# A change to a kernel

A Trainium2 kernel in raw Bass. Each change is traced through the code before it is run; then its result is given, and at the end why.

## The inputs

From the reference program:

~~~python
D_MODEL = 1024
BATCH = 1
SEQ = 256
DEPTH = 2
GMLP_GROUPS = 8
GMLP_GROUP_DIM = 64
GMLP_WIDTH = GMLP_GROUPS * GMLP_GROUP_DIM
CHUNK = 128
MLA_HEADS = 8
QK_NOPE_DIM = 64
QK_ROPE_DIM = 32
V_HEAD_DIM = 64
Q_LORA_RANK = 384
KV_LORA_RANK = 256
QK_HEAD_DIM = QK_NOPE_DIM + QK_ROPE_DIM
MLA_WIDTH = MLA_HEADS * V_HEAD_DIM
ROPE_THETA = 10000.0
Q_BLOCK = 128
IN_SPLITS = (
    GMLP_WIDTH,
    2 * GMLP_WIDTH,
    2 * GMLP_WIDTH + Q_LORA_RANK,
    2 * GMLP_WIDTH + Q_LORA_RANK + KV_LORA_RANK,
    2 * GMLP_WIDTH + Q_LORA_RANK + KV_LORA_RANK + QK_ROPE_DIM,
    2 * GMLP_WIDTH + Q_LORA_RANK + KV_LORA_RANK + QK_ROPE_DIM + D_MODEL,
)
IN_TOTAL = 2 * GMLP_WIDTH + Q_LORA_RANK + KV_LORA_RANK + QK_ROPE_DIM + 2 * D_MODEL
DENSE_FF = 2752
N_EXPERTS = 8
TOP_K = 2
EXPERT_FF = 3584
MOE_BLOCK = 128
N_DENSE = (DEPTH + 1) // 2
N_MOE = DEPTH // 2
EPS = 1e-6
kernel_name = "hybrid_gmlp_mla_moe_block"
_drawn_inputs = setup_inputs
def setup_inputs(seed: int = 0) -> dict:
    key = jax.random.key(seed)
    ks = iter(jax.random.split(key, 32))
    L, D = DEPTH, D_MODEL
    def nrm(shape, scale):
        return jax.random.normal(next(ks), shape, jnp.float32) * scale
    return {
        "x": nrm((BATCH, SEQ, D), 1.0),
        "c": nrm((BATCH, D), 1.0),
        "positions": jnp.broadcast_to(jnp.arange(SEQ, dtype=jnp.int32)[None, :], (BATCH, SEQ)),
        "ada_w": nrm((L, D, 6 * D), D ** -0.5),
        "ada_b": nrm((L, 6 * D), 0.02),
        "norm_mix_pre": 1.0 + nrm((L, D), 0.05),
        "norm_mix_post": 1.0 + nrm((L, D), 0.05),
        "norm_ffn_pre": 1.0 + nrm((L, D), 0.05),
        "norm_ffn_post": 1.0 + nrm((L, D), 0.05),
        "w_in": nrm((L, D, IN_TOTAL), D ** -0.5),
        "gmlp_ln_g": 1.0 + nrm((L, GMLP_WIDTH), 0.05),
        "gmlp_ln_b": nrm((L, GMLP_WIDTH), 0.02),
        "gmlp_ws": nrm((L, GMLP_GROUPS, CHUNK, CHUNK), CHUNK ** -0.5),
        "gmlp_bs": 1.0 + nrm((L, GMLP_GROUPS, CHUNK), 0.02),
        "mla_q_norm": 1.0 + nrm((L, Q_LORA_RANK), 0.05),
        "mla_w_uq": nrm((L, Q_LORA_RANK, MLA_HEADS * QK_HEAD_DIM), Q_LORA_RANK ** -0.5),
        "mla_kv_norm": 1.0 + nrm((L, KV_LORA_RANK), 0.05),
        "mla_w_ukv": nrm((L, KV_LORA_RANK, MLA_HEADS * (QK_NOPE_DIM + V_HEAD_DIM)), KV_LORA_RANK ** -0.5),
        "w_branch_a": nrm((L, GMLP_WIDTH, D), GMLP_WIDTH ** -0.5),
        "w_branch_b": nrm((L, MLA_WIDTH, D), MLA_WIDTH ** -0.5),
        "w_out": nrm((L, D, D), D ** -0.5),
        "ffn_w_gate": nrm((N_DENSE, D, DENSE_FF), D ** -0.5),
        "ffn_w_up": nrm((N_DENSE, D, DENSE_FF), D ** -0.5),
        "ffn_w_down": nrm((N_DENSE, DENSE_FF, D), DENSE_FF ** -0.5),
        "moe_router": nrm((N_MOE, D, N_EXPERTS), D ** -0.5),
        "moe_router_bias": nrm((N_MOE, N_EXPERTS), 0.01),
        "moe_w1": nrm((N_MOE, N_EXPERTS, D, EXPERT_FF), D ** -0.5),
        "moe_w3": nrm((N_MOE, N_EXPERTS, D, EXPERT_FF), D ** -0.5),
        "moe_w2": nrm((N_MOE, N_EXPERTS, EXPERT_FF, D), EXPERT_FF ** -0.5),
    }
def setup_inputs(seed=0):
    import zlib
    import numpy as np
    out = dict(_drawn_inputs(seed))
    spreads = {}
    factors = {'mla_q_norm': 5.888, 'gmlp_ln_b': 2.67}
    for name, (base, spread) in spreads.items():
        noise = np.random.default_rng([zlib.crc32(name.encode()), seed]).standard_normal(out[name].shape)
        drawn = base * np.exp(spread * noise) if base else spread * noise
        out[name] = __import__('jax').numpy.asarray(drawn.astype(out[name].dtype))
    for name, factor in factors.items():
        out[name] = (out[name] * factor).astype(out[name].dtype)
    return out
~~~

## The kernel

This version passes the check below. Parts that the changes do not touch are left out, as marked.

~~~python
from contextlib import ExitStack
import numpy as np
import concourse.bass as bass
from concourse import mybir
P = 128
D = 1024
SEQ = 256
T = SEQ // P
K = D // P
L = 2
GROUPS, GDIM = 8, 64
GW = GROUPS * GDIM
HEADS, NOPE, ROPE, VD = 8, 64, 32, 64
QKD = NOPE + ROPE
QR, KVR = 384, 256
QC, KC = QR // P, KVR // P
# ... lines 17 to 23 left out
EXPERTS = 8
FF_EXP = 3584
GRP = 512
NG = FF_EXP // GRP
SPARE = 3
ITEMS = EXPERTS + SPARE
CH = 2048
NRAW, NSPLIT = 6, 3
PER_ITEM = 6 * NG
# ... lines 33 to 45 left out
COL_QN = COL_NORM + L * 2 * K
COL_KVN = COL_QN + L * QC
# ... lines 48 to 68 left out
WEIGHTS = mixer_chunks(0) + ffn_chunks() + mixer_chunks(1)
CHUNK = {name: s for s, (name, _, _, _) in enumerate(WEIGHTS)}
NW = len(WEIGHTS)
# ... lines 72 to 77 left out
def stream():
    out = [("ada", a, q) for a in range(len(ADA_FIRST)) for q in range(4)]
    for s in range(NW):
        for a, (_, _, at) in enumerate(ADA_AT):
            if at <= s < at + 4:
                out.append(("ada", len(ADA_FIRST) + a, s - at))
        out.append(("w", s, 0))
    return out
STREAM = stream()
RAW_OF = {(kind, n, q): r for r, (kind, n, q) in enumerate(STREAM)}
NR = len(STREAM)
def ada_sums():
    out = []
    for a, (_, v, at) in enumerate(ADA_AT, len(ADA_FIRST)):
        for half in range(2 if v in (G_M, G_F) else 1):
# ... lines 93 to 107 stand in the diff
            return ctx.enter_context(nc.sbuf_tensor(name, shape, dt))
        def sem(name):
            return ctx.enter_context(nc.semaphore(name))
        raw = sb("raw", [P, NRAW, CH])
        hi = sb("hi", [P, NSPLIT, CH], f32r)
        lo = sb("lo", [P, NSPLIT, CH], f32r)
        x = sb("x_tok", [P, T, D])
        r2 = sb("r2", [P, T * D])
        r3 = sb("r3", [P, T * (HEADS + 1) * QKD + T * HEADS * QKD])
        r4 = sb("r4", [P, 4 * 512])
        r5 = sb("r5", [P, T * HEADS * VD])
        r6 = sb("r6", [P, 2 * HEADS * SEQ])
        r7 = sb("r7", [P, D])
        gate_m = sb("gate_m", [P, D])
        acc = sb("ada_acc", [P, D])
        hTh, hTl = (sb(n, [P, K, SEQ], f32r) for n in ("hT_hi", "hT_lo"))
        bTh, bTl = (sb(n, [P, K, SEQ], f32r) for n in ("bT_hi", "bT_lo"))
        cols = sb("cols", [P, COLS])
        silu_c = sb("silu_c", [P, K])
        AB = sb("scale_shift", [P, 2 * L, 2, K])
        ident = sb("ident", [P, P])
        ones = sb("ones", [P, P])
        before = sb("before", [P, P])
# ... lines 131 to 137 left out
        small = sb("small", [P, 4])
# ... lines 139 to 148 left out
        ps = ctx.enter_context(nc.psum_tensor("ps", [P, 8, 512], f32))
# ... lines 150 to 166 left out
        y_exp = r6[:, 0:T * D].rearrange("p (t d) -> p t d", t=T)
# ... lines 168 to 170 left out
        def col(at, n=1):
# ... lines 172 to 174 left out
        raw_full = [sem(f"raw_full{i}") for i in range(NRAW)]
        hi_done = sem("hi_done")
        raw_done = sem("raw_done")
        used = sem("used")
# ... lines 179 to 199 left out
        m_pos, m_gath, m_xf, m_xh, m_x = (sem(n) for n in ("m_pos", "m_gath", "m_xf", "m_xh", "m_x"))
        m_gt, m_gtc, m_silu, m_hb, m_t, m_hh, m_h = (sem(n) for n in ("m_gt", "m_gtc", "m_silu", "m_hb", "m_t", "m_hh", "m_h"))
        m_yc, m_sc, m_acc = sem("m_yc"), sem("m_sc"), sem("m_acc")
# ... lines 203 to 208 left out
        def _(sp):
            sp.dma_start(cols[:, :], A["cols"]).then_inc(consts_in, 16)
            sp.dma_start(x[:, :, :], A["x"].rearrange("b (t p) d -> p (b t) d", p=P)).then_inc(x_in, 16)
            for r, (kind, n, q) in enumerate(STREAM):
                if r >= NRAW:
                    sp.wait_ge(raw_done, r - NRAW + 1)
                if kind == "ada":
                    l, v = ADA[n]
                    src, e = A["w_ada"][l, v, q], CH
                else:
# ... lines 219 to 242 stand in the diff
            sp.wait_ge(out_done, 16 * T)
        @block.gpsimd
        def _(pool):
            pool.dma_start(pos_i[:, :], A["positions"]).then_inc(small_in, 16)
            pool.dma_start(rb[:, :], A["router_bias"].to_broadcast([P, EXPERTS])).then_inc(small_in, 16)
            def load_ws(l):
                pool.dma_start(r7[:, :], A["ws"][l]).then_inc(ws_in, 16)
            def load_ln(l):
                pool.dma_start(ln_g, A["ln_g"][l:l + 1].to_broadcast([P, GW])).then_inc(ln_in, 16)
                pool.dma_start(ln_b, A["ln_b"][l:l + 1].to_broadcast([P, GW])).then_inc(ln_in, 16)
            def load_post(dst, name, l, s):
                pool.dma_start(dst[:, :], A[name][l:l + 1].to_broadcast([P, D])).then_inc(s, 16)
# ... lines 255 to 261 left out
            pool.memset(ident[:, :], 0.0).then_inc(p_step, 1)
# ... lines 263 to 270 left out
            pool.iota(eidx_i[:, :], pattern=[[1, EXPERTS]], base=0, channel_multiplier=0).then_inc(p_step, 1)
# ... lines 272 to 278 left out
            pool.affine_select(out=lt_mask[:, :, :], in_=lt_mask[:, :, :], compare_op=ALU.is_gt, fill=0.0, base=0,
                               pattern=[[1, EXPERTS], [-1, EXPERTS]], channel_multiplier=0).then_inc(pool_setup, 1)
# ... lines 281 to 294 left out
        def _(act):
            done = [0]
            def hi_part(s):
                r = RAW_OF["w", s, 0]
                e = WEIGHTS[s][3]
                act.wait_ge(raw_full[r % NRAW], 16 * (r // NRAW + 1))
                if s >= NSPLIT:
                    act.wait_ge(used, s - NSPLIT + 1)
                act.activation(hi[:, s % NSPLIT, 0:e], raw[:, r % NRAW, 0:e], ACT.Copy).then_inc(hi_done, 1)
# ... lines 304 to 307 left out
            def need(name):
                act.wait_ge(used, CHUNK[name] + 1)
# ... lines 310 to 314 left out
            def h_hi(n):
                for b in range(4):
                    act.wait_ge(hf_ready, 4 * n + b + 1)
                    act.activation(hTh[:, 2 * b:2 * b + 2, :], hf[:, 2 * b:2 * b + 2, :], ACT.Copy).then_inc(hth_ready, 1)
            act.wait_ge(consts_in, 16)
            act.activation(cact[:, :], cols[:, COL_C:COL_C + K], ACT.Silu).then_inc(cact_ready, 1)
# ... lines 321 to 323 left out
            def mixer(l):
# ... lines 325 to 329 left out
                for t in range(T):
                    act.activation(lat[:, t, 0:QR], ps[:, 4 + t, 0:QR], ACT.Copy).then_inc(lat_copied, 1)
                upto(f"m{l}.kr1")
                need(f"m{l}.kr1")
                for t in range(T):
                    bank = [6, 0][t]
                    act.activation(lat[:, t, QR:QR + KVR], ps[:, bank, 0:KVR], ACT.Copy)
                    act.activation(qk[:, t, HEADS, NOPE:QKD], ps[:, bank, KVR:KVR + ROPE], ACT.Copy).then_inc(lat_copied, 1)
# ... lines 338 to 342 left out
                for kk in range(LATC):
                    act.wait_ge(latT_full, 3 * l + kk // 2 + 1)
                    at = COL_QN + l * QC + kk if kk < QC else COL_KVN + l * KC + kk - QC
                    act.activation(bTh[:, kk, :], ps[:, [5, 6, 0][kk // 2], (kk % 2) * SEQ:(kk % 2 + 1) * SEQ],
                                   ACT.Identity, scale=col(at)).then_inc(latTh_ready, 1)
# ... lines 348 to 352 left out
                for h in range(2):
                    upto(f"m{l}.uq{h}")
                    need(f"m{l}.uq{h}")
                    for t in range(T):
                        act.activation(qk[:, t, 4 * h:4 * h + 4, :],
                                       ps[:, [5, 6, 0, 1][2 * h + t], 0:QR].rearrange("p (h d) -> p h d", h=4),
                                       ACT.Copy).then_inc(attn_copied, 1)
                upto(f"m{l}.ukv")
                need(f"m{l}.ukv")
                for t in range(T):
                    act.activation(k_tok[:, t, :, 0:NOPE], ps[:, 2 + t, :].rearrange("p (h d) -> p h d", h=HEADS),
                                   ACT.Copy).then_inc(attn_copied, 1)
                for t in range(T):
                    act.activation(v_tok[:, t, :], ps[:, 4 + t, :], ACT.Copy).then_inc(attn_copied, 1)
                for j in range(4):
                    act.wait_ge(qT_full, 4 * l + j + 1)
                    act.activation(qT[:, 2 * j:2 * j + 2, :],
                                   ps[0:QKD, [6, 0, 1, 2][j], :].rearrange("p (h s) -> p h s", h=2),
                                   ACT.Copy).then_inc(qT_copied, 1)
# ... lines 372 to 379 left out
                def copy_pT(u):
# ... lines 381 to 383 left out
                    act.activation(pT[:, u % 4, :], ps[:, 1 + u, :], ACT.Copy).then_inc(pT_copied, 1)
# ... lines 385 to 387 left out
                for i in range(2 * T):
                    t = i % T
                    act.wait_ge(brT_full, 4 * l + i + 1)
                    act.activation(bTh[:, 4 * (i // T):4 * (i // T) + 4, t * P:(t + 1) * P],
                                   ps[:, [4, 5, 6, 0][i], :].rearrange("p (c s) -> p c s", c=4),
                                   ACT.Copy).then_inc(brTh_ready, 1)
# ... lines 394 to 403 left out
                for h in range(2):
                    act.activation(hTh[:, 4 * h:4 * h + 4, :], merged[:, 4 * h:4 * h + 4, :], ACT.Copy).then_inc(mth_ready, 1)
                upto(f"m{l}.wo3")
                need(f"m{l}.wo3")
                for t in range(T):
                    act.activation(y_sb[:, t, :].rearrange("p (c s) -> p c s", c=2), ps[:, 2 * t:2 * t + 2, :], ACT.Copy).then_inc(y_copied, 1)
                root(T)
            def ffn():
# ... lines 412 to 414 left out
                for j in range(FG):
                    upto(f"fu{j}")
                    need(f"fu{j}")
                    for i in (2 * j, 2 * j + 1):
                        if i >= 4:
                            act.wait_ge(hb_ready, i - 3)
                        act.activation(r4[:, (i % 4) * SEQ:(i % 4 + 1) * SEQ], ps[:, i % 3, 0:SEQ], ACT.Silu).then_inc(silu_done, 1)
                    for i in (2 * j, 2 * j + 1):
                        act.wait_ge(hb_done, i + 1)
                        if i >= K:
                            act.wait_ge(used, CHUNK[f"fd{(i - K) // 2}"] + 1)
                        act.activation(bTh[:, i % K, :], r4[:, (i % 4) * SEQ:(i % 4 + 1) * SEQ], ACT.Copy).then_inc(hbh_ready, 1)
                upto(f"fd{FG - 1}")
                need(f"fd{FG - 1}")
                for t in range(T):
                    act.activation(y_sb[:, t, :].rearrange("p (c s) -> p c s", c=2), ps[:, 3 + 2 * t:5 + 2 * t, :], ACT.Copy).then_inc(y_copied, 1)
                root(T)
            mixer(0)
            ffn()
            mixer(1)
            root(T)
# ... lines 436 to 495 stand in the diff
            steps = [0]
            def link(ins):
                steps[0] += 1
                ins.then_inc(v_step, 1)
                dve.wait_ge(v_step, steps[0])
            done, sums, gates = [0], [0], [0]
            def ada_quarter(a, q):
                l, v = ADA[a]
                r = RAW_OF["ada", a, q]
                dve.wait_ge(raw_full[r % NRAW], 16 * (r // NRAW + 1))
                if q == 0 and a:
                    dve.wait_ge(ada_full, sum(2 if ADA[b][1] in (G_M, G_F) else 1 for b in range(a)))
                for kk in range(2):
                    w = raw[:, r % NRAW, kk * D:(kk + 1) * D]
# ... lines 510 to 516 left out
                m.then_inc(raw_done, 1)
                dve.wait_ge(raw_done, r + 1)
# ... lines 519 to 525 left out
            def ada_use(a, half):
# ... lines 527 to 530 left out
                if v in (G_M, G_F):
# ... lines 532 to 534 left out
                    dve.tensor_tensor(g, ps[:, 7, :], g, ALU.mult).then_inc(ada_used, 1)
# ... lines 536 to 539 left out
                dve.tensor_tensor(what, ps[:, 7, 0:K], bias, ALU.add).then_inc(ada_used, 1)
# ... lines 541 to 543 left out
            def lo_part(s):
                r, e = RAW_OF["w", s, 0], WEIGHTS[s][3]
                dve.wait_ge(hi_done, s + 1)
                dve.tensor_tensor(lo[:, s % NSPLIT, 0:e], raw[:, r % NRAW, 0:e], hi[:, s % NSPLIT, 0:e].bitcast(f32),
                                  ALU.subtract).then_inc(raw_done, 1)
# ... lines 549 to 567 left out
            def h_part(n, first):
# ... lines 569 to 572 left out
                for t in range(T):
                    dve.tensor_scalar(xn[:, t, :], x[:, t, :], rstd[:, t:t + 1], None, ALU.mult).then_inc(xn_ready, 1)
# ... lines 575 to 582 left out
                def rest(b):
                    dve.wait_ge(hth_ready, 4 * n + b + 1)
                    dve.tensor_tensor(hTl[:, 2 * b:2 * b + 2, :], hf[:, 2 * b:2 * b + 2, :],
                                      hTh[:, 2 * b:2 * b + 2, :].bitcast(f32), ALU.subtract).then_inc(ht_ready, 1)
# ... lines 587 to 591 left out
            def post(n, y, gate):
# ... lines 593 to 600 left out
                for t in range(T):
                    dve.tensor_tensor(x[:, t, :], x[:, t, :], y[:, t, :], ALU.add).then_inc(x_done, 1)
# ... lines 603 to 635 left out
            def mixer(l):
# ... lines 637 to 650 left out
                for kk in range(LATC):
                    dve.wait_ge(latTh_ready, LATC * l + min(kk - kk % 2 + 2, LATC))
                    at = COL_QN + l * QC + kk if kk < QC else COL_KVN + l * KC + kk - QC
# ... lines 654 to 713 left out
                for t in range(T):
                    dve.wait_ge(p_ready, 6 * l + (2, 6)[t])
                    if t == 0:
                        src, dst = psum_p[:, 0:2, 0:4], rinv[:, 0, :].rearrange("p (a b) -> p a b", a=2)
                    else:
                        src, dst = psum_p[:, 2:6, 0:2], rinv[:, 1, :].rearrange("p (a b) -> p a b", a=4)
                    link(dve.reciprocal(dst, src))
                    dve.wait_ge(o_full, T * l + t + 1)
                    dve.tensor_tensor(o_tok[:, t, :].rearrange("p (h d) -> p h d", h=HEADS), ps[:, 2 + t, :].rearrange("p (h d) -> p h d", h=HEADS),
                                      rinv[:, t, :].unsqueeze(2).to_broadcast([P, HEADS, VD]), ALU.mult).then_inc(o_ready, 1)
                for i in range(2 * T):
# ... lines 725 to 727 left out
                    dve.tensor_tensor(bTl[:, dst[0], dst[1]], ps[:, [4, 5, 6, 0][i], :].rearrange("p (c s) -> p c s", c=4),
                                      bTh[:, dst[0], dst[1]].bitcast(f32), ALU.subtract).then_inc(brT_ready, 1)
                for j in range(4):
                    upto(f"m{l}.ab{j}")
                    dve.wait_ge(used, CHUNK[f"m{l}.ab{j}"] + 1)
                    for m_ in range(2):
# ... lines 734 to 737 left out
                        dve.tensor_tensor(merged[:, mm, :], sg[:, 0:SEQ], sg[:, SEQ:2 * SEQ], ALU.add).then_inc(mg_done, 1)
                for h in range(2):
                    dve.wait_ge(mth_ready, 2 * l + h + 1)
                    dve.tensor_tensor(hTl[:, 4 * h:4 * h + 4, :], merged[:, 4 * h:4 * h + 4, :],
                                      hTh[:, 4 * h:4 * h + 4, :].bitcast(f32), ALU.subtract).then_inc(mt_ready, 1)
# ... lines 743 to 745 left out
            def ffn():
                h_part(1, "fg0")
                for j in range(FG):
                    upto(f"fu{j}")
                    for i in (2 * j, 2 * j + 1):
                        a = r4[:, (i % 4) * SEQ:(i % 4 + 1) * SEQ]
                        dve.wait_ge(silu_done, i + 1)
                        dve.tensor_tensor(a, a, ps[:, i % 3, SEQ:2 * SEQ], ALU.mult).then_inc(hb_done, 1)
                    for i in (2 * j, 2 * j + 1):
                        dve.wait_ge(hbh_ready, i + 1)
                        dve.tensor_tensor(bTl[:, i % K, :], r4[:, (i % 4) * SEQ:(i % 4 + 1) * SEQ], bTh[:, i % K, :].bitcast(f32),
                                          ALU.subtract).then_inc(hb_ready, 1)
# ... lines 758 to 764 left out
            def route():
                E = EXPERTS
                at = [0]
# ... lines 768 to 778 left out
                ee, w2 = tile(E, E), tile(T, E)
# ... lines 780 to 803 left out
                for t in range(T):
                    slot = pos_tab[:, t, 0:E]
# ... lines 806 to 810 left out
                link(dve.tensor_tensor(ee, lt_mask[:, :, :], ov.unsqueeze(1).to_broadcast([P, E, E]), ALU.mult))
                link(dve.reduce_sum(orank, ee, AX))
                for j in range(SPARE):
                    link(dve.tensor_scalar(one, orank, float(j), None, ALU.is_equal))
                    link(dve.tensor_tensor(one, one, ov, ALU.mult))
                    link(dve.tensor_tensor(w2[:, 0, :], one, eidx[:, :], ALU.mult))
                    link(dve.reduce_sum(info_f[:, E + j:E + j + 1], w2[:, 0, :], AX))
                    for t in range(T):
                        link(dve.scalar_tensor_tensor(w2[:, t, :], pos_tab[:, t, 0:E], 1.0 - P, one, ALU.add, ALU.mult))
                    link(dve.reduce_sum(pos_tab[:, :, E + j:E + j + 1].rearrange("p t o -> p (t o)"), w2, AX))
                    link(dve.tensor_scalar(pos_tab[:, :, E + j], pos_tab[:, :, E + j], -1.0, None, ALU.add))
                    for t in range(T):
                        link(dve.tensor_tensor(w2[:, t, :], gate_tab[:, t, 0:E], one, ALU.mult))
                    link(dve.reduce_sum(gate_tab[:, :, E + j:E + j + 1].rearrange("p t o -> p (t o)"), w2, AX))
                dve.tensor_copy(info[:, :], info_f[:, :]).then_inc(route_ready, 1)
# ... lines 826 to 835 stand in the diff
                dve.tensor_copy(pg[:, 1, :], gate_tab[:, :, bass.ds(i, 1)].rearrange("p t o -> p (t o)")).then_inc(v_loop, 1)
                dve.wait_ge(v_loop, i + 1)
                for t in range(T):
                    dve.tensor_scalar(r4[:, t * P:(t + 1) * P], slots[:, :], pg[:, 0, t:t + 1], None, ALU.is_equal)
# ... lines 840 to 909 stand in the diff
            summed, gates = [0], [0]
            def three(o, wh, wl, mh, ml, first, last):
                pe.matmul(o, wh, mh, start=first, stop=False)
                pe.matmul(o, wh, ml, start=False, stop=False)
                return pe.matmul(o, wl, mh, start=False, stop=last)
            def ada_sum(a, half):
                l, v = ADA[a]
                if v in (G_M, G_F):
                    if half == 0:
                        gates[0] += 1
                    pe.wait_ge(ada_acc, gates[0])
                else:
                    pe.wait_ge(raw_done, RAW_OF["ada", a, 3] + 1)
# ... lines 923 to 931 left out
            def chunk(name):
                s = CHUNK[name]
                pe.wait_ge(raw_done, RAW_OF["w", s, 0] + 1)
                return hi[:, s % NSPLIT, :], lo[:, s % NSPLIT, :]
            def finish(name, m):
                m.then_inc(used, 1)
# ... lines 938 to 948 left out
            def by_token(name, l, width, banks):
                for h in range(2):
                    wh, wl = chunk(f"m{l}.{name}{h}")
# ... lines 952 to 961 left out
            def mixer(l):
# ... lines 963 to 976 left out
                for h in range(2):
                    wh, wl = chunk(f"m{l}.uq{h}")
# ... lines 979 to 986 left out
                wh, wl = chunk(f"m{l}.ukv")
# ... lines 988 to 1041 left out
                def weigh_v(t):
                    pe.wait_ge(pT_copied, 6 * l + (2, 6)[t])
                    for h in range(HEADS):
                        for kb in range(t + 1):
                            slot, c = (h // 4, h % 4) if t == 0 else ((2 + h // 2) % 4, (h % 2) * 2 + kb)
# ... lines 1047 to 1062 left out
                for j in range(4):
                    for half, name in enumerate((f"m{l}.ga{j}", f"m{l}.gb{j}")):
                        wh, wl = chunk(name)
# ... lines 1066 to 1073 left out
                    wh, wl = chunk(f"m{l}.ab{j}")
# ... lines 1075 to 1084 left out
                for j in range(4):
                    wh, wl = chunk(f"m{l}.wo{j}")
# ... lines 1087 to 1095 left out
            def ffn():
                h_turn(1)
                pe.wait_ge(ht_ready, 8)
                def down(j):
                    wh, wl = chunk(f"fd{j}")
                    pe.wait_ge(hb_ready, 2 * j + 2)
                    for t in range(T):
                        for half in range(2):
                            for i in (2 * j, 2 * j + 1):
                                rows = slice(LASTROW if i == FT - 1 else 0, P)
                                w = slice((i - 2 * j) * D + half * 512, (i - 2 * j) * D + (half + 1) * 512)
                                m = three(ps[:, 3 + 2 * t + half, :], bTh[rows, i % K, t * P:(t + 1) * P], bTl[rows, i % K, t * P:(t + 1) * P],
                                          wh[rows, w], wl[rows, w], i == 0, i == FT - 1)
                    finish(f"fd{j}", m)
                for j in range(FG):
                    for half, name in enumerate((f"fg{j}", f"fu{j}")):
                        wh, wl = chunk(name)
# ... lines 1113 to 1130 left out
            for t in range(T):
                for k in range(K):
                    m = pe.matmul(ps[:, 7, t * EXPERTS:(t + 1) * EXPERTS], hf[:, k, t * P:(t + 1) * P],
                                  col(COL_WR + k * EXPERTS, EXPERTS), start=(k == 0), stop=(k == K - 1))
            m.then_inc(router_full, 1)
            pe.wait_ge(sel_ready, 1)
            sel = r4[:, 2 * T * EXPERTS:3 * T * EXPERTS].rearrange("p (t e) -> p t e", t=T)
            for n, parts in enumerate((((before, 0),), ((ones, 0), (before, 1)), ((ones, 0), (ones, 1)))):
                for at, (w, t) in enumerate(parts):
                    m = pe.matmul(ps[:, 7, 32 + n * EXPERTS:32 + (n + 1) * EXPERTS], w[:, :], sel[:, t, :],
                                  start=(at == 0), stop=(at == len(parts) - 1))
            m.then_inc(count_full, 1)
            def gather(i, part):
                for kk in range(4):
                    k = 4 * part + kk
                    for t in range(T):
# ... lines 1147 to 1230 stand in the diff
    w = w.reshape(*lead, k // (kc * P), kc, P, n)
    return np.ascontiguousarray(np.swapaxes(w, -3, -2)).reshape(*lead, k // (kc * P), P, kc * n)
def cols_of(w, c):
    *lead, k, n = w.shape
    w = np.moveaxis(w.reshape(*lead, k // P, P, n // c, c), -2, -4)
    return np.ascontiguousarray(np.swapaxes(w, -3, -2)).reshape(*lead, n // c, P, k // P * c)
def channels(v):
    return np.moveaxis(v.reshape(*v.shape[:-1], v.shape[-1] // P, P), -1, 0).reshape(P, -1)
def lay_out(i):
    w_in = i["w_in"]
    u, v, cq, kr, ga, gb = np.split(w_in, np.cumsum([GW, GW, QR, KVR + ROPE, D]), axis=-1)
# ... lines 1242 to 1281 left out
~~~

## The check

Each version is built for the chip and then run in the instruction-level simulator with its race detector on. The run must end, and the outputs must be finite and agree with the reference within bounds. A version can fail by a data race, a semaphore race, a deadlock, NaN or inf, wrong values, a read of memory that it has not written, or a refusal by the build. The simulator fills memory that was never written with NaN and refuses most reads of bytes that still belong to an earlier tile.

## Change 1, to the kernel above

~~~diff
--- before.py
+++ after.py
@@ -93,15 +93,23 @@
             out.append((a, half, at + LAG_SUM * (1 + half), at + LAG_USE + LAG_SUM * half))
     return out
 SUMS = ada_sums()
-def item_chunks():
+def spot(kind, g, half=1, first=False):
+    if kind == "w2":
+        c = 6 * (g + 1) + 4 + half
+    else:
+        c = 6 * g + (0 if kind == "w1" else 2) + half
+    return c if first and c < 4 else c - 2
+def item_order(first):
     out = []
     for g in range(NG):
-        out += [("w1", g, 0), ("w1", g, 1), ("w3", g, 0), ("w3", g, 1)]
+        out += [(spot(kind, g, h, first), kind, g, h, False) for kind in ("w1", "w3") for h in range(2)]
         if g:
-            out += [("w2", g - 1, 0), ("w2", g - 1, 1)]
-    return out + [("w2", NG - 1, 0), ("w2", NG - 1, 1)]
-ITEM = item_chunks()
-AT = {key: p for p, key in enumerate(ITEM)}
+            out += [(spot("w2", g - 1, h), "w2", g - 1, h, False) for h in range(2)]
+        elif not first:
+            out += [(spot("w2", -1, h), "w2", NG - 1, h, True) for h in range(2)]
+    return out
+LAST = [(PER_ITEM - 2 + h, "w2", NG - 1, h, False) for h in range(2)]
+HS = [1024 + 512 * (g % 2 if g < NG - 1 else 2) for g in range(NG)]
 def build(nc, A, out):
     with ExitStack() as ctx:
         def sb(name, shape, dt=f32):
@@ -219,24 +227,25 @@
                     _, t, (a, b), e = WEIGHTS[n]
                     src = A[t][a, b]
                 sp.dma_start(raw[:, r % NRAW, 0:e], src).then_inc(raw_full[r % NRAW], 16)
-            def item_loads(i, expert, lo_p, hi_p):
-                for p in range(lo_p, hi_p):
-                    kind, g, half = ITEM[p % PER_ITEM]
-                    e = expert + p // PER_ITEM
-                    sp.wait_ge(raw_done, i * PER_ITEM + (NR + p - NRAW + 1))
+            def item_loads(i, chunks, expert):
+                for c, kind, g, half, before_ in chunks:
+                    sp.wait_ge(raw_done, i * PER_ITEM + (NR + c - NRAW + 1))
+                    e = expert - 1 if before_ else expert
                     src = A["moe_" + kind]
-                    src = src[bass.ds(e, 1), g, half, :, :].rearrange("e p n -> p (e n)") if not isinstance(e, int) \
-                        else src[e, g, half]
-                    slot = (NR + p) % NRAW
+                    src = src[e, g, half] if isinstance(e, int) else \
+                        src[bass.ds(e, 1), g, half, :, :].rearrange("e p n -> p (e n)")
+                    slot = (NR + c) % NRAW
                     sp.dma_start(raw[:, slot, :], src).then_inc(raw_full[slot], 16)
-            with sp.Fori(0, EXPERTS) as i:
-                item_loads(i, i, 0, PER_ITEM)
+            item_loads(0, item_order(True), 0)
+            with sp.Fori(1, EXPERTS) as i:
+                item_loads(i, item_order(False), i)
+            item_loads(EXPERTS - 1, LAST, EXPERTS - 1)
             sp.wait_ge(route_ready, 1)
             spare = sp.value_load(info[0:1, ITEMS:ITEMS + 1], min_val=0, max_val=SPARE)
             with sp.Fori(EXPERTS, ITEMS) as i:
                 with sp.If(i < spare + EXPERTS):
                     expert = sp.value_load(info[0:1, bass.ds(i, 1)], min_val=0, max_val=EXPERTS - 1)
-                    item_loads(i, expert, 0, PER_ITEM)
+                    item_loads(i, item_order(True) + LAST, expert)
             for t in range(T):
                 sp.wait_ge(x_done, 2 * L * T - T + 1 + t)
                 sp.dma_start(out[0, t * P:(t + 1) * P, :], x[:, t, :]).then_inc(out_done, 16)
@@ -436,60 +445,63 @@
             h_hi(3)
             act.wait_ge(ex_in, 1)
             act.activation(r4[:, 512:512 + T * EXPERTS], r4[:, 512:512 + T * EXPERTS], ACT.Exp).then_inc(ex_done, 1)
-            def item_hi(i, lo_p, hi_p):
-                for p in range(lo_p, hi_p):
-                    slot, s = (NR + p) % NRAW, (NW + p) % NSPLIT
-                    act.wait_ge(raw_full[slot], i * (16 * PER_ITEM // NRAW) + 16 * ((NR + p) // NRAW + 1))
-                    act.wait_ge(used, i * PER_ITEM + (NW + p - NSPLIT + 1))
+            def item_hi(i, lo_c, hi_c):
+                for c in range(lo_c, hi_c):
+                    slot, s = (NR + c) % NRAW, (NW + c) % NSPLIT
+                    act.wait_ge(raw_full[slot], i * (16 * PER_ITEM // NRAW) + 16 * ((NR + c) // NRAW + 1))
+                    act.wait_ge(used, i * PER_ITEM + (NW + c - NSPLIT + 1))
                     act.activation(hi[:, s, :], raw[:, slot, :], ACT.Copy).then_inc(hi_done, 1)
-            def gather_hi(i):
-                for h in range(2):
-                    act.wait_ge(m_xf, i * 2 + h + 1)
-                    act.activation(hTh[:, 4 * h:4 * h + 4, 0:P], r3[:, 512 * h:512 * h + 512].rearrange("p (k s) -> p k s", k=4),
-                                   ACT.Copy).then_inc(m_xh, 1)
-            def begin(i):
-                gather_hi(i)
-                item_hi(i, 0, 2)
-            def item(i, ahead):
-                at = [2]
-                def upto_p(p):
-                    p = min(p, PER_ITEM - 1 + (2 if ahead else 0))
-                    item_hi(i, at[0], p + 1)
-                    at[0] = max(at[0], p + 1)
-                def hidden_hi(g):
-                    act.wait_ge(m_t, i * NG + g + 1)
-                    act.activation(bTh[:, 0:4, 0:P], ps[:, 6, :].rearrange("p (c s) -> p c s", c=4), ACT.Copy).then_inc(m_hh, 1)
+            def gather_hi(i, par, h):
+                act.wait_ge(m_xf, i * 2 + h + 1)
+                act.activation(hTh[:, 4 * h:4 * h + 4, par * P:(par + 1) * P],
+                               r3[:, 512 * h:512 * h + 512].rearrange("p (k s) -> p k s", k=4), ACT.Copy).then_inc(m_xh, 1)
+            def hidden_hi(i, g):
+                act.wait_ge(m_t, i * NG + g + 1)
+                act.activation(bTh[:, 0:4, 0:P], ps[:, 6, :].rearrange("p (c s) -> p c s", c=4), ACT.Copy).then_inc(m_hh, 1)
+            def copy_y(i):
+                act.wait_ge(used, i * PER_ITEM + (NW + spot("w2", NG - 1) + 1))
+                act.activation(r5[:, :].rearrange("p (c s) -> p c s", c=2), ps[:, 4:6, :], ACT.Copy).then_inc(m_yc, 1)
+            def item(i, par, first, ahead):
+                if first:
+                    for h in range(2):
+                        gather_hi(i, par, h)
+                    item_hi(i, 0, 2)
+                at = [2 if first else 0]
+                def upto_c(c):
+                    item_hi(i, at[0], c + 1)
+                    at[0] = max(at[0], c + 1)
                 for g in range(NG):
-                    p = AT["w1", g, 1]
-                    upto_p(p + 2)
-                    act.wait_ge(used, i * PER_ITEM + (NW + p + 1))
-                    act.activation(r3[:, 1024 + 512 * (g % 2):1536 + 512 * (g % 2)], ps[:, g % 2, :], ACT.Silu).then_inc(m_silu, 1)
-                    if g == 0:
+                    c = spot("w1", g, 1, first)
+                    upto_c(c + 2)
+                    if g == 1 and not first:
+                        copy_y(i - 1)
+                    act.wait_ge(used, i * PER_ITEM + (NW + c + 1))
+                    act.activation(r3[:, HS[g]:HS[g] + GRP], ps[:, g % 2, :], ACT.Silu).then_inc(m_silu, 1)
+                    if g:
+                        hidden_hi(i, g - 1)
+                    elif not first:
+                        hidden_hi(i - 1, NG - 1)
+                    if g == 3:
                         act.wait_ge(m_gt, i + 1)
-                        act.activation(raw_gt(), ps[:, 7, 0:SEQ], ACT.Copy).then_inc(m_gtc, 1)
-                    else:
-                        hidden_hi(g - 1)
-                upto_p(AT["w2", NG - 2, 1] + 2)
-                if ahead:
-                    gather_hi(i + 1)
-                    upto_p(AT["w2", NG - 2, 1] + 3)
-                hidden_hi(NG - 1)
-                act.wait_ge(used, i * PER_ITEM + (NW + PER_ITEM))
-                act.activation(r5[:, :].rearrange("p (c s) -> p c s", c=2), ps[:, 4:6, :], ACT.Copy).then_inc(m_yc, 1)
-                if ahead:
-                    upto_p(PER_ITEM + 1)
-            def raw_gt():
-                return r4[:, 512:512 + SEQ]
-            begin(0)
-            with act.Fori(0, EXPERTS - 1) as i:
-                item(i, True)
-            item(EXPERTS - 1, False)
+                        act.activation(r4[:, 512:512 + SEQ], ps[:, 7, 0:SEQ], ACT.Copy).then_inc(m_gtc, 1)
+                    if ahead and g >= NG - 2:
+                        gather_hi(i + 1, 1 - par, g - (NG - 2))
+                upto_c(PER_ITEM - 1)
+            def drain(i):
+                hidden_hi(i, NG - 1)
+                copy_y(i)
+            item(0, 0, True, True)
+            with act.Fori(0, EXPERTS // 2 - 1) as j:
+                item(j * 2 + 1, 1, False, True)
+                item(j * 2 + 2, 0, False, True)
+            item(EXPERTS - 1, 1, False, False)
+            drain(EXPERTS - 1)
             act.wait_ge(route_ready, 1)
             spare = act.value_load(info[0:1, ITEMS:ITEMS + 1], min_val=0, max_val=SPARE)
             with act.Fori(EXPERTS, ITEMS) as i:
                 with act.If(i < spare + EXPERTS):
-                    begin(i)
-                    item(i, False)
+                    item(i, 0, True, False)
+                    drain(i)
             root(T)
         @block.vector
         def _(dve):
@@ -826,10 +838,10 @@
             route()
             dve.wait_ge(route_ready, 1)
             dve.memset(r6[:, 0:T * D], 0.0).then_inc(m_acc, 1)
-            def item_lo(i, lo_p, hi_p):
-                for p in range(lo_p, hi_p):
-                    slot, s = (NR + p) % NRAW, (NW + p) % NSPLIT
-                    dve.wait_ge(hi_done, i * PER_ITEM + (NW + p + 1))
+            def item_lo(i, lo_c, hi_c):
+                for c in range(lo_c, hi_c):
+                    slot, s = (NR + c) % NRAW, (NW + c) % NSPLIT
+                    dve.wait_ge(hi_done, i * PER_ITEM + (NW + c + 1))
                     dve.tensor_tensor(lo[:, s, :], raw[:, slot, :], hi[:, s, :].bitcast(f32), ALU.subtract).then_inc(raw_done, 1)
             def select(i):
                 dve.tensor_copy(pg[:, 0, :], pos_tab[:, :, bass.ds(i, 1)].rearrange("p t o -> p (t o)"))
@@ -840,70 +852,84 @@
                     m = dve.tensor_scalar(r4[:, 256 + t * P:256 + (t + 1) * P], slots[:, :], pg[:, 0, t:t + 1], pg[:, 1, t:t + 1],
                                           ALU.is_equal, ALU.mult)
                 m.then_inc(m_pos, 1)
-            def gathered(i):
-                for h in range(2):
-                    dve.wait_ge(m_gath, i * 2 + h + 1)
-                    for kk in range(4):
-                        k = 4 * h + kk
-                        m = dve.tensor_scalar(r3[:, k * P:(k + 1) * P], ps[:, 7, kk * P:(kk + 1) * P],
-                                              AB[:, 3, 0, k:k + 1], AB[:, 3, 1, k:k + 1], ALU.mult, ALU.add)
-                    m.then_inc(m_xf, 1)
-                for h in range(2):
-                    dve.wait_ge(m_xh, i * 2 + h + 1)
-                    dve.tensor_tensor(hTl[:, 4 * h:4 * h + 4, 0:P], r3[:, 512 * h:512 * h + 512].rearrange("p (k s) -> p k s", k=4),
-                                      hTh[:, 4 * h:4 * h + 4, 0:P].bitcast(f32), ALU.subtract).then_inc(m_x, 1)
-            def begin(i):
-                select(i)
-                gathered(i)
-                item_lo(i, 0, 2)
-            def item(i, ahead):
-                at = [2]
-                def upto_p(p):
-                    p = min(p, PER_ITEM - 1 + (2 if ahead else 0))
-                    item_lo(i, at[0], p + 1)
-                    at[0] = max(at[0], p + 1)
-                def hidden(g):
-                    a = r3[:, 1024 + 512 * (g % 2):1536 + 512 * (g % 2)]
-                    dve.wait_ge(m_silu, i * NG + g + 1)
-                    dve.wait_ge(used, i * PER_ITEM + (NW + AT["w3", g, 1] + 1))
-                    dve.tensor_tensor(a, a, ps[:, 2 + g % 2, :], ALU.mult).then_inc(m_hb, 1)
-                def hidden_lo(g):
-                    dve.wait_ge(m_hh, i * NG + g + 1)
-                    dve.tensor_tensor(bTl[:, 0:4, 0:P], ps[:, 6, :].rearrange("p (c s) -> p c s", c=4),
-                                      bTh[:, 0:4, 0:P].bitcast(f32), ALU.subtract).then_inc(m_h, 1)
+            def gathered(i, h):
+                dve.wait_ge(m_gath, i * 2 + h + 1)
+                for kk in range(4):
+                    k = 4 * h + kk
+                    m = dve.tensor_scalar(r3[:, k * P:(k + 1) * P], ps[:, 7, kk * P:(kk + 1) * P],
+                                          AB[:, 3, 0, k:k + 1], AB[:, 3, 1, k:k + 1], ALU.mult, ALU.add)
+                m.then_inc(m_xf, 1)
+            def gathered_lo(i, par, h):
+                dve.wait_ge(m_xh, i * 2 + h + 1)
+                at = slice(par * P, (par + 1) * P)
+                dve.tensor_tensor(hTl[:, 4 * h:4 * h + 4, at], r3[:, 512 * h:512 * h + 512].rearrange("p (k s) -> p k s", k=4),
+                                  hTh[:, 4 * h:4 * h + 4, at].bitcast(f32), ALU.subtract).then_inc(m_x, 1)
+            def hidden(i, g, first):
+                a = r3[:, HS[g]:HS[g] + GRP]
+                dve.wait_ge(m_silu, i * NG + g + 1)
+                dve.wait_ge(used, i * PER_ITEM + (NW + spot("w3", g, 1, first) + 1))
+                dve.tensor_tensor(a, a, ps[:, 2 + g % 2, :], ALU.mult).then_inc(m_hb, 1)
+            def hidden_lo(i, g):
+                dve.wait_ge(m_hh, i * NG + g + 1)
+                dve.tensor_tensor(bTl[:, 0:4, 0:P], ps[:, 6, :].rearrange("p (c s) -> p c s", c=4),
+                                  bTh[:, 0:4, 0:P].bitcast(f32), ALU.subtract).then_inc(m_h, 1)
+            def add_y(i, q):
+                ya = y_exp[:, q // 2, (q % 2) * 512:(q % 2 + 1) * 512]
+                if q == 0:
+                    dve.wait_ge(m_acc, i * 4 + 1)
+                dve.wait_ge(m_sc, i * 4 + q + 1)
+                dve.tensor_tensor(ya, ya, ps[:, 7, :], ALU.add).then_inc(m_acc, 1)
+            def item(i, par, first, ahead):
+                if first:
+                    if not ahead:
+                        dve.wait_ge(m_gt, i)
+                    select(i)
+                    for h in range(2):
+                        gathered(i, h)
+                    for h in range(2):
+                        gathered_lo(i, par, h)
+                    item_lo(i, 0, 2)
+                at = [2 if first else 0]
+                def upto_c(c):
+                    item_lo(i, at[0], c + 1)
+                    at[0] = max(at[0], c + 1)
                 for g in range(NG):
+                    upto_c(spot("w1", g, 1, first) + 2)
                     if g:
-                        upto_p(AT["w1", g, 1] + 2)
-                        hidden_lo(g - 1)
-                    upto_p(AT["w3", g, 1] + 2)
-                    hidden(g)
-                    if g == 3 and ahead:
+                        hidden_lo(i, g - 1)
+                    elif not first:
+                        hidden_lo(i - 1, NG - 1)
+                    if not first and g in (1, 2):
+                        add_y(i - 1, 2 * g - 2)
+                    if ahead and g == 4:
                         dve.wait_ge(m_gt, i + 1)
                         select(i + 1)
-                upto_p(AT["w2", NG - 2, 1] + 2)
-                if ahead:
-                    gathered(i + 1)
-                    upto_p(AT["w2", NG - 2, 1] + 3)
-                hidden_lo(NG - 1)
-                if ahead:
-                    upto_p(PER_ITEM + 1)
-                dve.wait_ge(m_acc, i * 4 + 1)
+                    if ahead and g >= NG - 2:
+                        gathered(i + 1, g - (NG - 2))
+                    upto_c(spot("w3", g, 1, first) + 2)
+                    hidden(i, g, first)
+                    if not first and g in (1, 2):
+                        add_y(i - 1, 2 * g - 1)
+                    if ahead and g >= NG - 2:
+                        gathered_lo(i + 1, 1 - par, g - (NG - 2))
+                upto_c(PER_ITEM - 1)
+            def drain(i):
+                hidden_lo(i, NG - 1)
                 for q in range(4):
-                    ya = y_exp[:, q // 2, (q % 2) * 512:(q % 2 + 1) * 512]
-                    dve.wait_ge(m_sc, i * 4 + q + 1)
-                    dve.tensor_tensor(ya, ya, ps[:, 7, :], ALU.add).then_inc(m_acc, 1)
-                if not ahead:
-                    dve.wait_ge(m_acc, i * 4 + 5)
-                    dve.memset(small[:, 0:1], 0.0)
-            begin(0)
-            with dve.Fori(0, EXPERTS - 1) as i:
-                item(i, True)
-            item(EXPERTS - 1, False)
+                    add_y(i, q)
+                dve.wait_ge(m_acc, i * 4 + 5)
+                dve.memset(small[:, 0:1], 0.0)
+            item(0, 0, True, True)
+            with dve.Fori(0, EXPERTS // 2 - 1) as j:
+                item(j * 2 + 1, 1, False, True)
+                item(j * 2 + 2, 0, False, True)
+            item(EXPERTS - 1, 1, False, False)
+            drain(EXPERTS - 1)
             spare = dve.value_load(info[0:1, ITEMS:ITEMS + 1], min_val=0, max_val=SPARE)
             with dve.Fori(EXPERTS, ITEMS) as i:
                 with dve.If(i < spare + EXPERTS):
-                    begin(i)
-                    item(i, False)
+                    item(i, 0, True, False)
+                    drain(i)
             post(3, y_exp, gate_f)
         @block.tensor
         def _(pe):
@@ -1147,84 +1173,101 @@
                         m = pe.matmul(ps[:, 7, kk * P:(kk + 1) * P], xn[:, t, k * P:(k + 1) * P], r4[:, t * P:(t + 1) * P],
                                       start=(t == 0), stop=(t == T - 1))
                 m.then_inc(m_gath, 1)
-            def begin(i):
-                pe.wait_ge(m_pos, i + 1)
-                pe.wait_ge(m_acc, i * 4 + 1)
-                gather(i, 0)
-                pe.wait_ge(m_xf, i * 2 + 1)
-                gather(i, 1)
-            def item(i, ahead):
-                def part(p):
-                    pe.wait_ge(raw_done, i * PER_ITEM + (NR + p + 1))
-                    s = (NW + p) % NSPLIT
-                    return hi[:, s, :], lo[:, s, :]
+            def item(i, par, first, ahead):
+                def part(c):
+                    pe.wait_ge(raw_done, i * PER_ITEM + (NR + c + 1))
+                    return hi[:, (NW + c) % NSPLIT, :], lo[:, (NW + c) % NSPLIT, :]
                 def up(kind, g):
                     for half in range(2):
-                        wh, wl = part(AT[kind, g, half])
+                        wh, wl = part(spot(kind, g, half, first))
                         for kk in range(4):
                             k = 4 * half + kk
                             w = slice(kk * GRP, (kk + 1) * GRP)
-                            m = three(ps[:, (0 if kind == "w1" else 2) + g % 2, :], hTh[:, k, 0:P], hTl[:, k, 0:P],
+                            at = slice(par * P, (par + 1) * P)
+                            m = three(ps[:, (0 if kind == "w1" else 2) + g % 2, :], hTh[:, k, at], hTl[:, k, at],
                                       wh[:, w], wl[:, w], k == 0, k == K - 1)
                         m.then_inc(used, 1)
-                def turn(g):
-                    pe.wait_ge(m_hb, i * NG + g + 1)
-                    for c in range(4):
-                        a = 1024 + 512 * (g % 2) + c * P
-                        m = pe.transpose(ps[:, 6, c * P:(c + 1) * P], r3[:, a:a + P], ident[:, :])
-                    m.then_inc(m_t, 1)
-                def down(g):
-                    pe.wait_ge(m_h, i * NG + g + 1)
-                    for half in range(2):
-                        wh, wl = part(AT["w2", g, half])
-                        for cc in range(2):
-                            c = 2 * half + cc
-                            for q in range(2):
-                                w = slice(cc * D + q * 512, cc * D + (q + 1) * 512)
-                                m = three(ps[:, 4 + q, :], bTh[:, c, 0:P], bTl[:, c, 0:P], wh[:, w], wl[:, w],
-                                          g == 0 and c == 0, g == NG - 1 and c == 3)
-                        m.then_inc(used, 1)
+                if first:
+                    pe.wait_ge(m_pos, i + 1)
+                    pe.wait_ge(m_acc, i * 4 + 1)
+                    gather(i, 0)
+                    pe.wait_ge(m_xf, i * 2 + 1)
+                    gather(i, 1)
+                else:
+                    pe.wait_ge(m_silu, i * NG)
                 pe.wait_ge(m_x, i * 2 + 2)
                 for g in range(NG):
                     up("w1", g)
-                    if g == 0:
+                    if g:
+                        turn(i, g - 1)
+                    elif not first:
+                        turn(i - 1, NG - 1)
+                    if g == 1 and not first:
+                        pe.wait_ge(m_yc, i)
+                        scatter(i - 1, 0)
+                    if g == 3:
                         pe.wait_ge(m_acc, i * 4 + 1)
                         for t in range(T):
                             m = pe.transpose(ps[:, 7, t * P:(t + 1) * P], r4[:, 256 + t * P:256 + (t + 1) * P], ident[:, :])
                         m.then_inc(m_gt, 1)
-                    else:
-                        turn(g - 1)
+                    if ahead and g == NG - 2:
+                        pe.wait_ge(m_gtc, i + 1)
+                        pe.wait_ge(m_pos, i + 2)
+                        gather(i + 1, 0)
+                    if ahead and g == NG - 1:
+                        pe.wait_ge(m_xf, i * 2 + 3)
+                        gather(i + 1, 1)
                     up("w3", g)
+                    if g in (1, 2) and not first:
+                        scatter(i - 1, 2 * g - 1)
                     if g:
-                        down(g - 1)
-                if ahead:
-                    pe.wait_ge(m_gtc, i + 1)
-                    pe.wait_ge(m_pos, i + 2)
-                    gather(i + 1, 0)
-                    pe.wait_ge(m_xf, i * 2 + 3)
-                    gather(i + 1, 1)
-                turn(NG - 1)
-                down(NG - 1)
+                        down(i, g - 1, spot("w2", g - 1, 0))
+                    elif not first:
+                        down(i - 1, NG - 1, spot("w2", NG - 1, 0))
+                    if g == 1 and not first:
+                        scatter(i - 1, 2)
+            def turn(i, g):
+                pe.wait_ge(m_hb, i * NG + g + 1)
+                for c in range(4):
+                    m = pe.transpose(ps[:, 6, c * P:(c + 1) * P], r3[:, HS[g] + c * P:HS[g] + (c + 1) * P], ident[:, :])
+                m.then_inc(m_t, 1)
+            def down(i, g, c0, late=0):
+                pe.wait_ge(m_h, i * NG + g + 1)
+                for half in range(2):
+                    n = c0 + half + late
+                    pe.wait_ge(raw_done, i * PER_ITEM + (NR + n + 1))
+                    wh, wl = hi[:, (NW + n) % NSPLIT, :], lo[:, (NW + n) % NSPLIT, :]
+                    for cc in range(2):
+                        c = 2 * half + cc
+                        for q in range(2):
+                            w = slice(cc * D + q * 512, cc * D + (q + 1) * 512)
+                            m = three(ps[:, 4 + q, :], bTh[:, c, 0:P], bTl[:, c, 0:P], wh[:, w], wl[:, w],
+                                      g == 0 and c == 0, g == NG - 1 and c == 3)
+                    m.then_inc(used, 1)
+            def scatter(i, q):
+                if q:
+                    pe.wait_ge(m_acc, i * 4 + 1 + q)
+                m = pe.matmul(ps[:, 7, :], r4[:, 512 + (q // 2) * P:512 + (q // 2 + 1) * P], r5[:, (q % 2) * 512:(q % 2 + 1) * 512],
+                              start=True, stop=True)
+                m.then_inc(m_sc, 1)
+            def drain(i):
+                turn(i, NG - 1)
+                down(i, NG - 1, PER_ITEM - 2)
                 pe.wait_ge(m_yc, i + 1)
-                if ahead:
-                    pe.wait_ge(m_xf, i * 2 + 4)
-                else:
-                    pe.wait_ge(m_gtc, i + 1)
+                pe.wait_ge(m_gtc, i + 1)
                 for q in range(4):
-                    if q:
-                        pe.wait_ge(m_acc, i * 4 + 1 + q)
-                    m = pe.matmul(ps[:, 7, :], r4[:, 512 + (q // 2) * P:512 + (q // 2 + 1) * P], r5[:, (q % 2) * 512:(q % 2 + 1) * 512],
-                                  start=True, stop=True)
-                    m.then_inc(m_sc, 1)
-            begin(0)
-            with pe.Fori(0, EXPERTS - 1) as i:
-                item(i, True)
-            item(EXPERTS - 1, False)
+                    scatter(i, q)
+            item(0, 0, True, True)
+            with pe.Fori(0, EXPERTS // 2 - 1) as j:
+                item(j * 2 + 1, 1, False, True)
+                item(j * 2 + 2, 0, False, True)
+            item(EXPERTS - 1, 1, False, False)
+            drain(EXPERTS - 1)
             spare = pe.value_load(info[0:1, ITEMS:ITEMS + 1], min_val=0, max_val=SPARE)
             with pe.Fori(EXPERTS, ITEMS) as i:
                 with pe.If(i < spare + EXPERTS):
-                    begin(i)
-                    item(i, False)
+                    item(i, 0, True, False)
+                    drain(i)
 OUT_SHAPE = (1, SEQ, D)
 def rows_of(w, kc, tiles=None):
     *lead, k, n = w.shape
~~~

### Trace

1. Inventory, in diff order.
 - Top: `item_chunks`/`ITEM`/`AT` become `spot`, `item_order`, `LAST`, and `HS` (columns of r3).
 - SP: item 0, then `Fori(1, EXPERTS)`, then `LAST`; touches raw slots, `raw_done`, `raw_full`.
 - ACT: `item_hi`, `gather_hi` with `par`, `hidden_hi`, `copy_y`, `item`, `drain`; touches hi, hTh, bTh, r3, r4[512:768], r5, banks 0, 1, 4-7, `used`, `m_yc`, `m_gtc`.
 - DVE: `gathered`, `gathered_lo`, `hidden`, `hidden_lo`, `add_y`, `drain`; touches lo, hTl, bTl, r3, r6, banks 2, 3, 6, 7, `m_acc`.
 - PE: `item`, `turn`, `down`, `scatter`, `drain`; touches all banks, `used`, `m_sc`, `m_t`, `m_gt`.

2. Numbering. NG = 3584/512 = 7, PER_ITEM = 42. For a first item, w1/w3 of g=0 give c = 0..3, g=1 gives 4..7, w2 of g=0 gives 8, 9, and w2 of g=5 gives 38, 39. For a later item, w1 g=0 gives -2, -1, w3 gives 0, 1, `spot("w2", -1, h)` gives 2, 3, and w1 g=1 gives 4, 5. Chunk -2 of item i is chunk 40 of item i-1. Item 0 loads 40 chunks, items 1 to 7 load 42 each, and `LAST` adds 40, 41 of item 7, so 336 = 8*42 in total. The counts tile with no gap.

3. Slots. 42 % 6 = 0 and 42 % 3 = 0, so negative c keeps the same slot formulas. `i * (16 * PER_ITEM // NRAW)` is 112 per item, seven loads on each of six slots. The raw stream is consistent.

4. Does `HS` fit? HS[6] = 2048, ending at 2560; r3 holds 2*9*96 + 2*8*96 = 3264 columns. It fits. Whether another MoE-time view lies in r3[2048:2560] is in left-out lines.

5. Do hidden slots collide? silu(i,0) writes 1024 after `used` of chunk -1; `turn(i-1,4)` read 1024 in g=5 of the previous item, earlier on PE. The Trainium skill's tensor engine page says matmuls complete in program order, so that `used` count covers the read. HS[6] is read by `turn(i-1, 6)` in g=0 and rewritten only in g=6. No overlap.

6. Banks 0 and 2 across items: g=6 and the next g=0 both use bank 0. `pe.wait_ge(m_silu, i * NG)` covers the ACT read. Bank 2 is read by hidden(i-1,6), and `turn(i-1, 6)` waits `m_hb` = 7i before `up("w3", 0)`. Closed by those waits.

7. Bank 7 in a middle item i=3. `m_x` >= 8 precedes everything. scatter(2,0) follows `pe.wait_ge(m_yc, i)`; scatters 1, 2, 3 wait `m_acc` 10, 11, 12; g=3 waits `m_acc` >= 13, after all four adds. The transpose goes to ACT by `m_gt`; gather(4,0) waits `m_gtc` >= 4 and gather(4,1) waits `m_xf` >= 9. Each use is ordered. ACT's rewrite of r4[512:768] follows `m_gt` >= 4, after scatter(2,3).

8. Banks 4, 5: down(i,0) starts after PE's `m_yc` >= i in g=1, so copy_y(i-1) has read them. Bank 6: the next turn follows a down that waited `m_h`, and hidden_lo waited `m_hh`. Ordered.

9. Could hi/lo issue order block inside an item? Trip g=0 for i=1: ACT does hi 0, 1 (chunk 1 needs `used` through -2), silu, hidden_hi(0,6). DVE does lo 0, 1, hidden_lo(0,6), then lo 2, 3, whose hi come in ACT's g=1 `upto_c(7)`. hi 5 needs chunk 2 used: PE's down(0,6) needs `m_h` and raw 2, both available. hi 7 needs chunk 4 used, available. ACT's copy_y(0) comes after that and waits `used` >= 0*42 + NW + spot("w2",6) + 1. The default half is 1: 6*7 + 4 + 1 - 2 = 45, so NW + 46, which is chunk 3 of item 1. PE reaches it in down(0,6). This trip passes.

10. End of item i, i=1: ACT's gather_hi(2,·,1) waits `m_xf`, from DVE gathered(2,1), issued before lo 38, 39. Then hi 38..41; hi 41 needs chunk 38 used, supplied by down(1,5). The handoff runs.

11. Hidden parity halves: gather_hi(i+1) writes the other half of hTh, whose last readers are item i-1's matmuls, before PE's gather(i+1). Clean. The loop trips j = 0, 1, 2 cover items 1..6, then item 7.

12. Is the wait in `copy_y` also right in `drain`? It reads `act.wait_ge(used, i * PER_ITEM + (NW + spot("w2", NG - 1) + 1))`. For drain(7) that asks for 294 + NW + 46 = NW + 340. PE's side calls `down(i, NG - 1, PER_ITEM - 2)`, chunks 40 and 41, each half with `m.then_inc(used, 1)`.

13. Total of `used` by then: NW from the earlier weights; item 0 adds 40, items 1 to 7 add 42 each, giving 334; drain adds 2, giving NW + 336. The wait needs four more. The position 45 holds only when w2 of g=6 sits inside a following item at chunks 2, 3; in a drain it sits at 40, 41.

14. Can a later PE instruction supply the four? After `down`, PE's drain does `pe.wait_ge(m_yc, i + 1)`, that is `m_yc` >= 8. Printed increments of `m_yc` come only from copy_y, seven of them from copy_y(0..6) in items 1..7. The eighth is the activation behind the unmet wait. ACT waits on `used` NW + 340, PE waits on `m_yc` 8; the next `used` increments would be in a spare item behind PE's wait. DVE's add_y(7,0) also waits on `m_sc`, and SP on `x_done` at the end. Nothing frees the cycle.

15. Remaining: `down` in drain reads raw_done at NR + 40 + half + 1, produced by `upto_c(PER_ITEM - 1)`; the hidden_hi wait `m_t` >= 56 is met. Only copy_y carries the wrong position. Any active spare item would have the same mismatch.

16. Weighing: the traced accesses of items 0 to 7 are ordered, and no race was found. The stop in drain(7) depends on no data and no timing. Expected: ACT stands at `used` >= NW + 340 with the count at NW + 336, PE at `m_yc` >= 8, and the kernel never finishes.

Verdict before the run: it deadlocks (chance of passing: 2 in 100).

### Result

The version deadlocked.

~~~text
DeadlockException: Deadlock detected!
simulate(): machine quiescent with 11 timeline(s) still parked — deadlock:
  Core 0: PE waits for ACT, ACT waits for PE.
  The program has branches, so an instruction said to be still to come may never run.
  Core 0: PE is stuck at I-11932 (EventSemaphore, just before kernel.py:1250): m_yc (Sem185) is 7 and must be >= 8. ACT I-2543 (Activation, kernel.py:463) would add 1, but ACT is stuck at it; 1 more instruction would add to it.
  Core 0: ACT is stuck at I-2543 (Activation, kernel.py:463): used (Sem111) is 423 and must be >= 427. PE I-12006 (Matmult, kernel.py:940) would add 1, but comes 44 instructions after I-11932, where PE is stuck; 41 more instructions would add to it.
  Core 0: SP is stuck at I-910 (DMACopy, kernel.py:251): x_done (Sem162) is 6 and must be >= 7. DVE I-5349 (TensorTensor, kernel.py:614) would add 1, but comes 165 instructions after I-5030, where DVE is stuck; 1 more instruction would add to it.
  Core 0: PL is stuck at I-12716 (EventSemaphore, just afte
~~~

## Trying a fix

Steps 12 to 14 found this fault. In the message, `used` is 423 and must be at least 427, which are NW + 336 and NW + 340 with NW = 87. PE's line, `m_yc` at 7 against 8, is the other half of that cycle.

~~~diff
--- before.py
+++ after.py
@@ -459,6 +459,6 @@
                 act.wait_ge(m_t, i * NG + g + 1)
                 act.activation(bTh[:, 0:4, 0:P], ps[:, 6, :].rearrange("p (c s) -> p c s", c=4), ACT.Copy).then_inc(m_hh, 1)
-            def copy_y(i):
-                act.wait_ge(used, i * PER_ITEM + (NW + spot("w2", NG - 1) + 1))
+            def copy_y(i, c=spot("w2", NG - 1)):
+                act.wait_ge(used, i * PER_ITEM + (NW + c + 1))
                 act.activation(r5[:, :].rearrange("p (c s) -> p c s", c=2), ps[:, 4:6, :], ACT.Copy).then_inc(m_yc, 1)
             def item(i, par, first, ahead):
@@ -490,5 +490,5 @@
             def drain(i):
                 hidden_hi(i, NG - 1)
-                copy_y(i)
+                copy_y(i, PER_ITEM - 1)
             item(0, 0, True, True)
             with act.Fori(0, EXPERTS // 2 - 1) as j:
~~~

With c = 41, drain(7) waits for NW + 336 = 423, the count after both halves of PE's last `down`, so banks 4 and 5 are complete before the copy. The calls inside items keep position 45. PE's next `used` increment comes only behind `m_yc`. SP had already reached `x_done`, so spare items appear inactive in this run. Wrong values or a race hidden behind the stop in the final drain remain possible, but the traced waits order its accesses. Chance of passing: 90 in 100.

The patched version passed the check.

The run confirms that `copy_y(i, PER_ITEM - 1)` cures the cycle. By the code it adds no order: the call inside an item keeps position 45, so the deferred last w2 and its overlap remain. Nothing of the change is given up. Spare items were probably inactive in the run, so their calls to `drain` stay unproven, though the same arithmetic serves them. The patched version was not run on a chip. The printed code shows no other place with this slip.

## Why change 1 failed

The rule, from the code: `copy_y` may wait only for a `used` total that PE reaches before PE waits for that copy.

Before the change the wait was `i * PER_ITEM + (NW + PER_ITEM)`, the item's own last chunk, in every call.

A chip would hang too: the Trainium skill's page on debugging hangs lists unsatisfiable semaphore waits as a cause. That is not run.

The trace in hindsight. Steps 12 to 14 decided it, and they hold: the wait, the count and PE's place behind `m_yc` all match the message, and the patched version passed with only that wait corrected.

Step 15 leaves a term out of a number: "reads raw_done at NR + 40 + half + 1" lacks `i * PER_ITEM`. For item 7 the value is 294 + NR + 40 + half + 1. The conclusion stands, since PE got past `down`.

Step 9's wait inside an item, at chunk 3 of item 1, is borne out by `m_yc` reaching 7, and SP's stop at `x_done` confirms its place in step 14. Step 4 left the use of r3[2048:2560] to left-out lines; the pass shows no conflict there. Step 15's remark on spare items follows from the code, but no run is known to have tested it.

To carry over. When work is deferred into the next loop trip and also done in a separate drain, compute each shared helper's semaphore target at both call sites and compare it with the producer's total there, including what the producer waits for next.
